# A change to a kernel

A Trainium2 kernel in Tile. Each change is traced through the code before it is run; then its result is given, and at the end why.

## The inputs

From the reference program:

~~~python
D_MODEL = 1024
BATCH = 1
SEQ = 1024
DEPTH = 2
N_A_LAYERS = DEPTH // 2
N_B_LAYERS = DEPTH - N_A_LAYERS
SSM_GROUP = 16
SSM_GROUPS = D_MODEL // SSM_GROUP
SSM_STATE = 64
DT_MIN = 0.001
DT_MAX = 0.1
HEAD_DIM = 64
HEADS_PER_GROUP = D_MODEL // HEAD_DIM
DILATED_GROUPS = ((128, 1), (512, 4), (2048, 16))
N_DIL = len(DILATED_GROUPS)
BAND = DILATED_GROUPS[0][0] // DILATED_GROUPS[0][1]
MAX_DIL = max(d for _, d in DILATED_GROUPS)
ATT_WIDTH = N_DIL * HEADS_PER_GROUP * HEAD_DIM
MERGED_WIDTH = HEADS_PER_GROUP * HEAD_DIM
NEG_BIG = -1e30
REL_BUCKETS = 32
REL_MAX_DIST = 2048
D_FF = 2816
CONV_WIDTH = 3
DN_ALPHA = (2.0 * DEPTH) ** 0.25
DN_BETA = (8.0 * DEPTH) ** -0.25
LN_EPS = 1e-5
kernel_name = 'yoco_s5_dilated_attn_deepnorm_trunk'
~~~

The reference program's inputs, by name, type and shape:

~~~text
x: float32 [1, 1024, 1024]
s5_lam_re: float32 [1, 64, 64]
s5_lam_im: float32 [1, 64, 64]
s5_log_dt: float32 [1, 64]
s5_b_re: float32 [1, 64, 64, 16]
s5_b_im: float32 [1, 64, 64, 16]
s5_c_re: float32 [1, 64, 16, 64]
s5_c_im: float32 [1, 64, 16, 64]
s5_d: float32 [1, 64, 16]
s5_w_glu: float32 [1, 1024, 1024]
s5_b_glu: float32 [1, 1024]
s5_w_out: float32 [1, 1024, 1024]
attn_w_kv: float32 [1024, 6144]
attn_w_q: float32 [1, 1024, 3072]
attn_w_out: float32 [1, 1024, 1024]
rel_bias: float32 [32, 48]
ffn_w_up: float32 [2, 1024, 5632]
ffn_conv_w: float32 [2, 3, 5632]
ffn_conv_b: float32 [2, 5632]
ffn_w_down: float32 [2, 2816, 1024]
ln_gain: float32 [2, 2, 1024]
ln_bias: float32 [2, 2, 1024]
~~~

## The kernel

This version passes the check below. Parts that the changes do not touch are left out, as marked.

~~~python
import math
from contextlib import ExitStack
import numpy as np
import concourse.bass as bass
import concourse.tile as tile
from concourse import mybir
from concourse.bass import ds, ts
F32 = mybir.dt.float32
F32R = mybir.dt.float32r
I32 = mybir.dt.int32
AF = mybir.ActivationFunctionType
ALU = mybir.AluOpType
AX = mybir.AxisListType
PSUM = bass.MemoryType.PSUM
DRAM = bass.MemoryType.DRAM
P = 128
D = 1024
T = 1024
KT = 8
DFF = 2816
NF = DFF // P
ALPHA = (2.0 * 2) ** 0.25
# ... lines 23 to 25 left out
        self.net, self.pool, self.bufs = net, pool, bufs
    def tile(self, shape, dt, tag, name=None):
        bufs = self.bufs[tag] if tag in self.bufs else self.bufs["other"]
        return self.pool.tile(shape, dt, tag=tag, name=self.net.nm(name or tag), bufs=bufs)
class Net:
# ... lines 31 to 34 left out
    def pool(self, name, ctx=None, space=None, **bufs):
        kw = {} if space is None else {"space": space}
        p = (ctx or self.ctx).enter_context(self.tc.tile_pool(name=name, bufs=1, **kw))
        return Pool(self, p, bufs)
    def nm(self, s):
        self.n += 1
        return f"{s}_{self.n}"
    def persistent(self):
        nc, tc = self.nc, self.tc
        self.cp = self.pool("cp", other=1)
        self.ident = self.cp.tile([P, P], F32, "ident")
        self.lnT = self.cp.tile([P, 4, 2, KT], F32, "lnT")
        self.small = self.pool("small", other=3, fac=8)
    def load_persistent(self):
        self.nc.sync.dma_start(self.ident[:], self.a["ident"])
        self.nc.sync.dma_start(self.lnT[:], self.a["lnT"])
    def weight_pools(self, nw, nraw):
        self.rawp = self.pool("rawp", raw=nraw)
        self.wp = self.pool("wp", w=nw)
    def wload(self, src, pool=None, tag="w"):
        nc = self.nc
        pool = pool or self.wp
        raw = self.rawp.tile([P, D], F32, "raw", "raw")
        nc.sync.dma_start(raw[:], src)
        hi = pool.tile([P, D], F32R, tag, "wh")
        lo = pool.tile([P, D], F32R, tag, "wl")
        self.split(raw[:], hi[:], lo[:])
        return hi, lo
    def split(self, x, hi, lo, eng=None):
        nc = self.nc
        nc.scalar.copy(hi, x)
        (eng or nc.vector).tensor_tensor(out=lo, in0=x, in1=hi.bitcast(F32), op=ALU.subtract)
    def mm3(self, out, lh, ll, rh, rl, first, last):
        nc = self.nc
        nc.tensor.matmul(out, lh, rh, start=first, stop=False)
        nc.tensor.matmul(out, lh, rl, start=False, stop=False)
        nc.tensor.matmul(out, ll, rh, start=False, stop=last)
    def alloc_T(self, pool, name):
        return [[None] * 2 for _ in range(KT)]
    def type1(self, ps, w, xT, halves=(0, 1)):
        wh = w[0][:].rearrange("p (k c) -> p k c", k=KT)
        wl = w[1][:].rearrange("p (k c) -> p k c", k=KT)
        for hf in halves:
            o = ps[:, hf * 512 : hf * 512 + 512]
            for k in range(KT):
                x = xT[k][hf]
                self.mm3(o, wh[:, k, :], wl[:, k, :], x[:, 0, :], x[:, 1, :], k == 0, k == KT - 1)
    def ln_stats(self, acc):
        nc, sp = self.nc, self.small
        st = sp.tile([P, 2, 6], F32, "st")
        for h in range(2):
            nc.vector.bn_stats(out=st[:, h, :], in_=acc[:, h * 512 : h * 512 + 512])
# ... lines 87 to 100 left out
    def ln_apply(self, acc):
        mv, r = self.ln_stats(acc)
        self.nc.vector.tensor_scalar(
            out=acc[:], in0=acc[:], scalar1=mv[:, 0:1], scalar2=r[:], op0=ALU.subtract, op1=ALU.mult
        )
    def ln_affine(self, acc, gb, eng):
        eng.tensor_tensor(out=acc[:], in0=acc[:], in1=gb[0][:], op=ALU.mult)
        eng.tensor_tensor(out=acc[:], in0=acc[:], in1=gb[1][:], op=ALU.add)
    def ln_final(self, acc, gb, tt):
        nc = self.nc
        mv, r = self.ln_stats(acc)
        nc.vector.scalar_tensor_tensor(
            out=acc[:], in0=acc[:], scalar=mv[:, 0:1], in1=gb[0][:], op0=ALU.subtract, op1=ALU.mult
        )
        if tt < 6:
            nc.scalar.mul(acc[:], acc[:], r[:])
            nc.gpsimd.tensor_tensor(out=acc[:], in0=acc[:], in1=gb[1][:], op=ALU.add)
        else:
            nc.vector.scalar_tensor_tensor(
                out=acc[:], in0=acc[:], scalar=r[:], in1=gb[1][:], op0=ALU.mult, op1=ALU.add
            )
    def load_gb(self, pool, i, tag="x"):
        r = []
        for j in range(2):
            t = pool.tile([P, D], F32, tag, "gb")
            self.nc.sync.dma_start(t[:], self.a["ln"][i, j : j + 1, :].broadcast_to([P, D]))
            r.append(t)
# ... lines 128 to 226 stand in the diff
    oh = np.zeros((64, NG, LB), np.float32)
    for g, dil in enumerate((1, 4, 16)):
        for j in range(LB):
            d = 255 - j
            if g < 2:
                ok, dist = 0 <= d <= 128, d * dil
            else:
                ok, dist = d >= 0 and d % 4 == 0, d * 4
            if ok:
                oh[t5_bucket(dist), g, j] = 1.0
            else:
                oh[32, g, j] = 1.0
    return oh
def t5_bucket(dist):
    exact = 16
    if dist < exact:
        return int(dist)
    dd = np.float32(max(dist, 1))
    large = exact + int(np.array(np.log(dd / exact) / math.log(2048 / exact) * (32 - exact)).astype(np.int64))
    return min(large, 31)
def attn_bias_rows(net, pool, ps1):
    nc, a = net.nc, net.a
# ... lines 249 to 253 left out
    net.brow = net.dp.tile([NG, 16, LB], F32, name="brow")
    for g in range(NG):
        raw = pool.tile([P, 2, 512], F32, "s", "oh")
        nc.sync.dma_start(raw[0:64, 0, 0:LB], a["onehot"][:, g])
        ps = ps1.tile([P, 512], F32, "t", "bps")
        nc.tensor.matmul(ps[0:32, 0:LB], rb[:, g, :], raw[0:64, 0, 0:LB], start=True, stop=True)
        nc.scalar.copy(raw[0:16, 1, 0:LB], ps[0:16, 0:LB])
        nc.sync.dma_start(net.brow[g], raw[0:16, 1, 0:LB])
def attn_bias(net):
    net.bscr = []
    for g in range(NG):
        scr = net.dp.tile([16, P, LB], F32, name=f"bscr{g}")
        net.nc.gpsimd.dma_start(scr[:], net.brow[g].unsqueeze(1).broadcast_to([16, P, LB]))
        net.bscr.append(scr)
def skew(scr, h0, q0, qstep, nq):
    ap = scr[:]
    off = ap.offset + h0 * P * LB + q0 * (LB - 1) + 127
    return bass.AP(ap.tensor, off, [[qstep * (LB - 1), nq], [P * LB, 2], [1, 256]])
def tok_cols(xh, g, j):
    if g == 0:
        q = (j % 4) * P
        return slice(q, q + P)
    return slice(j // 2, 512, 4)
def tile_half(g, j):
    return j // 4 if g == 0 else j % 2
def value_tile(net, blk, j, hT, ws, ps, st):
    nc, g = net.nc, blk // 2
    hf = tile_half(g, j)
    for k in range(KT):
        x = hT[k][hf]
        cols = tok_cols(x, g, j)
        wh, wl = (w[:, (k % 2) * 512 : (k % 2) * 512 + 512] for w in ws[k // 2])
        net.mm3(ps, x[:, 0, cols], x[:, 1, cols], wh, wl, k == 0, k == KT - 1)
    (nc.scalar.copy if j % 2 else nc.vector.tensor_copy)(st.rearrange("p a b -> p (a b)"), ps)
    h0 = 4 * (blk % 2)
    nc.sync.dma_start(net.vscr[g, h0 : h0 + 4, :, j, :].rearrange("h p c -> p h c"), st)
def values_first(net, hT, pool):
    net.vscr = net.dp.tile([NG, 8, P, 8, P], F32, name="vscr")
    ws = [net.wload(net.a["w_v"][0, i], **({"pool": pool, "tag": "x"} if i > 1 else {})) for i in range(4)]
    for j in range(4):
        ps = net.psp.tile([P, T], F32, "mm", "v0")
        st = pool.tile([P, 8, P], F32, "x", "vs")
        value_tile(net, 0, j, hT, ws, ps[:, 0:512], st[:, 0:4])
    return ws[:2]
def attention(net, hT, ap, ws):
    nc = net.nc
    net.evn = 0
    for blk in range(2 * NG):
        if blk:
            ws = [net.wload(net.a["w_v"][blk, i], **({"pool": ap, "tag": "q"} if i < 3 else {})) for i in range(4)]
        else:
            ws = ws + [net.wload(net.a["w_v"][0, i], pool=ap, tag="q") for i in (2, 3)]
        for j in range(8) if blk else range(4, 8):
            ps = net.psA.tile([P, 512], F32, "mm", "v")
            st = ap.tile([P, 4, P], F32, "pt", "vs")
            value_tile(net, blk, j, hT, ws, ps[:], st[:])
    net.oscr = net.dp.tile([8, P, T], F32, name="oscr")
    nxt = Pair(net, 0, hT, ap)
    nxt.proj(0)
    for hp in range(8):
# ... lines 314 to 318 left out
        if hp < 7:
            nxt = Pair(net, hp + 1, hT, ap)
            nxt.proj(0)
        oT = pair.output()
    row = [[net.xp.tile([P, 2, 512], F32R, "x", "gT") for k in range(KT)] for _ in range(2)]
    for k in range(KT):
        if k < 7:
            raw = net.rawp.tile([P, T], F32, "raw", "oraw")
            nc.sync.dma_start(raw[:], net.oscr[k])
        else:
            raw = oT
        for hf in range(2):
            x = row[hf][k]
            net.split(raw[:, hf * 512 : hf * 512 + 512], x[:, 0, :], x[:, 1, :], nc.gpsimd if k < 7 else nc.vector)
    return [[row[hf][k] for hf in range(2)] for k in range(KT)]
def proj(net, w, hT, g, isq, ap):
    nc = net.nc
    wh = w[0][:].rearrange("p (k c) -> p k c", k=KT)
    wl = w[1][:].rearrange("p (k c) -> p k c", k=KT)
    X = [ap.tile([P, T], F32R, "q", "qs") for _ in range(2)]
    kl = None if isq else [ap.tile([P, T], F32R, "q", "kl") for _ in range(2)]
    for hf in range(2):
        sl = slice(hf * 512, hf * 512 + 512)
        ps = net.psA.tile([P, 512], F32, "mm", "qk")
        for k in range(KT):
            x = hT[k][hf]
            net.mm3(ps[:], wh[:, k, :], wl[:, k, :], x[:, 0, :], x[:, 1, :], k == 0, k == KT - 1)
        hi, lo = (ap.tile([P, 512], F32R, "qt", n) for n in ("qh", "ql"))
        def view(t, src):
            if g == 0 and not isq:
                return t
            if g == 0:
                return t.rearrange("p (n i r) -> p n r i" if src else "p (n r i) -> p n r i", n=4, r=4)
            return t.rearrange("p (q r) -> p r q" if src else "p (r q) -> p r q", r=4)
        i, h_, l_ = view(ps[:], True), view(hi[:], False), view(lo[:], False)
        if isq:
            nc.scalar.copy(h_, i)
            nc.vector.tensor_tensor(out=l_, in0=i, in1=h_.bitcast(F32), op=ALU.subtract)
        else:
            nc.scalar.mul(h_, i, 0.125)
            nc.vector.scalar_tensor_tensor(
                out=l_, in0=i, scalar=0.125, in1=h_.bitcast(F32), op0=ALU.mult, op1=ALU.subtract
            )
        for h in range(2):
            r = slice(64 * h, 64 * h + 64)
            for c in range(2):
                o = slice(64 * c, 64 * c + 64)
                if isq:
                    nc.sync.dma_start(X[h][o, sl].bitcast(F32), (lo if c else hi)[r].bitcast(F32))
                else:
                    nc.sync.dma_start(X[h][o, sl].bitcast(F32), hi[r].bitcast(F32))
                    nc.sync.dma_start(kl[h][o, sl].bitcast(F32), lo[r].bitcast(F32))
    return X, kl
class Pair:
    def __init__(self, net, hp, hT, ap):
        nc = net.nc
        self.net, self.hp, self.hT, self.ap = net, hp, hT, ap
# ... lines 376 to 381 left out
    def proj(self, g):
        net, hp = self.net, self.hp
        self.qk[g] = [
            proj(net, net.wload(net.a[w][hp, g]), self.hT, g, w == "w_q", self.ap) for w in ("w_q", "w_k")
        ]
    def scores(self, g):
        net, nc, ap, sp, bt = self.net, self.net.nc, self.ap, self.net.asp, self.bt
        if g == 0:
            self.p1 = [ap.tile([P, 8, 256], F32, "p1", "p1") for _ in range(2)]
            self.p4 = [ap.tile([P, 4, 768], F32, "p4", "p4") for _ in range(2)]
# ... lines 392 to 394 left out
        p1, p4, st1, mg = self.p1, self.p4, self.st1, self.mg
        q, k = self.qk[g]
        def ttr(out, s, b, m):
            nc.vector.tensor_tensor_reduce(
                out=out, in0=s, in1=b, scale=1.0, scalar=-3.0e38, op0=ALU.add, op1=ALU.max, accum_out=m
# ... lines 400 to 408 left out
        for h in range(2):
            if g == 0:
                for j in range(4):
                    ps = net.psS.tile([P, 512], F32, "s", "s")
                    for t in range(2):
                        n = 2 * j + t
                        lo = 128 if n == 0 else 0
                        o = ps[:, 256 * t + lo : 256 * t + 256]
                        smm(o, h, slice(n * P, n * P + P), slice((n - 1) * P + lo, n * P + P))
                    for t in range(2):
                        n = 2 * j + t
                        lo = 128 if n == 0 else 0
                        ttr(p1[h][:, n, lo:], ps[:, 256 * t + lo : 256 * t + 256], bt[:, 0, h, lo:], st1[:, h, 0, n : n + 1])
                nm = sp.tile([P, 8], F32, "nm1", "nm1")
                nc.vector.tensor_scalar(out=nm[:], in0=st1[:, h, 0], scalar1=-1.0, scalar2=None, op0=ALU.mult)
                for n in range(8):
                    x = p1[h][:, n, 128 if n == 0 else 0 :]
                    nc.scalar.activation(x, x, AF.Exp, bias=nm[:, n : n + 1], accum_out=st1[:, h, 1, n : n + 1])
            else:
                ps = net.psS.tile([P, 512], F32, "s", "s")
                for r in range(4):
                    sl = slice(r * P, r * P + P)
                    smm(ps[:, r * P : r * P + P], h, sl, sl)
                for r in range(4):
                    ttr(p4[h][:, r, (g - 1) * P : g * P], ps[:, r * P : r * P + P], bt[:, g, h, P:], mg[:, g - 1, h, 2 * r : 2 * r + 1])
                for j in range(2):
                    ps = net.psS.tile([P, 512], F32, "s", "s")
                    for t in range(2):
                        r = 2 * j + t
                        smm(ps[:, t * 256 : t * 256 + 256], h, slice(512 + r * P, 640 + r * P), r)
                    for t in range(2):
                        r = 2 * j + t
                        ttr(p4[h][:, r, g * 256 : g * 256 + 256], ps[:, t * 256 : t * 256 + 256], bt[:, g, h, :], mg[:, g - 1, h, 2 * r + 1 : 2 * r + 2])
                if g == 2 and self.hp == 7:
                    self.exps(h)
    def exps(self, h):
        nc, sp, p4, st4 = self.net.nc, self.net.asp, self.p4[h], self.st4[:, h]
# ... lines 446 to 448 left out
        for c, x in self.tiles4(h):
            nc.scalar.activation(x, x, AF.Exp, bias=nm[:, c : c + 1], accum_out=st4[:, 1, c : c + 1])
    def tiles4(self, h):
        p4 = self.p4[h]
        return [(2 * r + n, p4[:, r, 256:768] if n else p4[:, r, 0:256]) for r in range(4) for n in range(2)]
    def exchange(self, st, n, a, b):
        net, nc = self.net, self.net.nc
# ... lines 456 to 460 left out
        ps = net.psS.tile([P, 512], F32, "s", "x")
# ... lines 462 to 465 left out
    def softmax(self):
# ... lines 467 to 470 left out
        ps = self.exchange(st4[:].rearrange("p h s c -> p (h s c)"), 4, "r", "n")
        for r in range(4):
            R = slice(32 * r, 32 * r + 32)
# ... lines 474 to 478 left out
        for i, s in enumerate((st1, x)):
            nc.vector.tensor_tensor(out=e[:, i], in0=s[:, :, 0], in1=M[:], op=ALU.subtract)
        nc.scalar.activation(e[:], e[:], AF.Exp)
        for i, s in enumerate((st1, x)):
# ... lines 483 to 488 left out
        ps = self.exchange(g[:].rearrange("p h c -> p (h c)"), 2, "n", "a")
        f1 = t([2, 8], "f1")
        nc.vector.tensor_tensor(out=f1[:], in0=e[:, 0], in1=M[:], op=ALU.mult)
        for a in range(4):
            A = slice(32 * a, 32 * a + 32)
            nc.vector.tensor_copy(
                f4[A].rearrange("p h (r n) -> p h r n", r=4), ps[A, :, :, :, a]
# ... lines 496 to 507 left out
    def output(self):
        net, nc, ap, p1, p4 = self.net, self.net.nc, self.ap, self.p1, self.p4
# ... lines 510 to 518 left out
        def transposed(blocks):
            n = len(blocks) * P
            ps = net.psT.tile([P, 512], F32, "s", "t")
            for i, b in enumerate(blocks):
                nc.tensor.transpose(ps[:, i * P : i * P + P], b, net.ident[:])
            t = ap.tile([P, 512], F32, "pt", "pt")
            net.evn += 1
            (nc.scalar.copy if net.evn % 2 else nc.vector.tensor_copy)(t[:, :n], ps[:, :n])
            return t
        def pv(o, pieces):
# ... lines 529 to 534 left out
        for b0, b1 in ((0, 2), (4, 6), (1, 3), (5, 7)):
# ... lines 536 to 543 left out
            for i, b in enumerate((b0, b1)):
                v = V[0][:, b, :]
                c = i * 256
                st, last = b in (0, 4), b in (3, 7)
# ... lines 548 to 581 left out
    net.psA = net.pool("psA", ctx, PSUM, mm=2)
    net.psS = net.pool("psS", ctx, PSUM, s=4)
    net.psT = net.psS
    net.psO = net.pool("psO", ctx, PSUM, o=1)
    net.asp = net.pool("asp", ctx, eye4=1, mask4=1, bd=1, x1=1, y=1, g4=1, other=2)
    net.eye4 = net.asp.tile([P, P], F32, "eye4")
    net.mask4 = net.asp.tile([P, 4], F32, "mask4")
# ... lines 589 to 595 left out
def half_pi_parts():
    r, parts = math.pi / 2, []
    for _ in range(3):
# ... lines 599 to 603 left out
class S5:
    def __init__(self, net, sp, cs, psv, ps1):
        self.net, self.nc = net, net.nc
# ... lines 607 to 609 left out
    def ts(self, x, s1, op0, s2=None, op1=None, e=None):
# ... lines 611 to 615 left out
    def tt(self, x, y, op, e=None):
        o = self.t()
        (e or self.nc.vector).tensor_tensor(out=o[:], in0=x[:], in1=y[:], op=op)
        return o
# ... lines 620 to 628 left out
        return self.ts(self.ts(x, s, ALU.mult, MAGIC, ALU.add, e), MAGIC, ALU.subtract, e=e)
# ... lines 630 to 640 left out
    def together(*gens):
        res, left = [None] * len(gens), list(enumerate(gens))
# ... lines 643 to 672 left out
    def g_sincos(self, th):
# ... lines 674 to 696 left out
        s1 = self.stt(na, 1.0, ALU.add, s, ALU.mult); yield
        s2 = self.tt(s, sq, ALU.mult); yield
        c1 = self.stt(na, 1.0, ALU.add, c, ALU.mult); yield
        c2 = self.tt(c, sq, ALU.mult); yield
# ... lines 701 to 727 left out
    def load_params(self):
# ... lines 729 to 733 left out
        raw = self.s("braw")
# ... lines 735 to 743 left out
    def params(self):
        net, nc, cs = self.net, self.nc, self.cs
        ld, lr, li = self.par
# ... lines 747 to 769 left out
        self.tmp[e2] = [rt[:, i] for i in range(2)]
# ... lines 771 to 781 left out
        self.co, _ = self.together(self.g_coeff(sn, cn, mag, lr, li, rd), self.g_powers(self.pw, 4, e))
        self.npi = cs.tile([P, 32, 9], F32, "npi")
        nc.scalar.mul(self.npi[:], self.pw[:, 1], -1.0)
        self.raw, self.bb = self.bb, [cs.tile([P, 32, 16], F32, f"nb{n}") for n in "ri"]
        self.inputs(0, 8)
    def inputs(self, m0, m1):
        e, ms, sh = self.nc.vector, slice(m0, m1), [P, m1 - m0, 16]
        t = [x[:, : 16 * sh[1]].rearrange("p (m c) -> p m c", c=16) for x in self.big[0]]
        raw, nb = [x[:, ms] for x in self.raw], [x[:, ms] for x in self.bb]
# ... lines 791 to 820 left out
    def g_cmul(self, o, x, y, t, eng, conj=False):
        e = eng.tensor_tensor
        sh = [P, 2] + list(x.shape[2:])
        yr, yi = ((y[:, 0], y[:, 1]) if not isinstance(y, list) else y)
        e(out=t[0], in0=x, in1=yr.unsqueeze(1).broadcast_to(sh), op=ALU.mult); yield
        e(out=t[1], in0=x, in1=yi.unsqueeze(1).broadcast_to(sh), op=ALU.mult); yield
        e(out=o[:, 0], in0=t[0][:, 0], in1=t[1][:, 1], op=ALU.add if conj else ALU.subtract); yield
        e(out=o[:, 1], in0=t[0][:, 1], in1=t[1][:, 0], op=ALU.subtract if conj else ALU.add); yield
    def g_cmulp(self, o, x, y, t, eng):
# ... lines 830 to 832 left out
        e(out=o[0], in0=t[0], in1=t[1], op=ALU.subtract); yield
# ... lines 834 to 845 left out
    def st_c0(self, j):
        S, ps_ = self.S[j], slice(4 * j, 4 * j + 4)
        S["W3"] = [self.sp.tile([P, 4, 9, 16], F32, "w3") for _ in range(2)]
        bz = self.bz[j % 2]
        for i in range(2):
            self.nc.scalar.copy(S["W3"][i][:, :, 0], self.cc[i][:, ps_, :])
            for g in range(2):
                s = slice(64 * g, 64 * g + 64)
                self.nc.scalar.copy(bz[s, i, :, g, :], self.bb[i][s, 4 * j : 4 * j + 4, :])
    def st_w3(self, j, eng):
        ps_ = slice(4 * j, 4 * j + 4)
        pk = [self.pw[:, i, ps_, 1:].unsqueeze(3).broadcast_to([P, 4, 8, 16]) for i in range(2)]
        ck = [w[:, ps_, :].unsqueeze(2).broadcast_to([P, 4, 8, 16]) for w in self.cc]
        t3 = self.big[0 if eng is self.nc.vector else 1]
        t3 = [t[:, :512].rearrange("p (m k c) -> p m k c", m=4, k=8) for t in t3]
        self.cmulp([w[:, :, 1:] for w in self.S[j]["W3"]], ck, pk, t3, eng)
    def st_ra(self, j, eng):
        S, ps_ = self.S[j], slice(4 * j, 4 * j + 4)
# ... lines 864 to 866 left out
        t = self.big[0 if eng is self.nc.vector else 1]
# ... lines 868 to 870 left out
    def st_rq(self, j):
        S = self.S[j]
# ... lines 873 to 877 left out
    def st_rb(self, j, eng):
        S, q = self.S[j], self.S[j]["q"]
        r = S["R"][:].rearrange("p i (m a c) -> p i m a c", m=4, a=2)
        eng.tensor_tensor(out=r[:, 0, :, 1], in0=q[:, 0, 0], in1=q[:, 1, 1], op=ALU.subtract)
        eng.tensor_tensor(out=r[:, 1, :, 1], in0=q[:, 0, 1], in1=q[:, 1, 0], op=ALU.add)
    def st_r8(self, j):
        nc, ps_ = self.nc, slice(4 * j, 4 * j + 4)
# ... lines 885 to 887 left out
        nc.scalar.copy(r8v[:, :, 1:], self.r8[:, ps_].unsqueeze(2).broadcast_to([P, 4, P - 1]))
        self.S[j]["r8"] = r8
    def st_wt(self, j):
        net, nc, ps_, S = self.net, self.nc, slice(4 * j, 4 * j + 4), self.S[j]
# ... lines 892 to 894 left out
        x = [[None, None] for _ in range(2)]
# ... lines 896 to 901 left out
    def st_w1(self, j):
        net, nc, S = self.net, self.nc, self.S[j]
        x = S["wt"]
        W1 = self.s("W1")
        for i in range(2):
            ps = self.ps1.tile([P, 512], F32, "t", "w1")
            for m in range(4):
                for n in range(2):
                    nc.tensor.matmul(
                        ps[:, m * P : m * P + P], x[i][n][:, m * P : m * P + P],
                        (self.neg if n and not i else net.ident)[:], start=(n == 0), stop=(n == 1),
                    )
            nc.scalar.copy(W1[:, i], ps[:])
        S["W1"] = W1
    def st_w2(self, j):
        nc, S = self.nc, self.S[j]
        ps = self.ps1.tile([P, 512], F32, "t", "mr")
# ... lines 919 to 926 left out
        nc.scalar.copy(ms[:], ps[:, 0:P])
# ... lines 928 to 940 left out
    def st_v(self, j):
        S = self.S[j]
        ps = self.psv.tile([P, 2, 512], F32, "v")
# ... lines 944 to 964 left out
    def st_y(self, j):
        nc, S = self.nc, self.S[j]
        Y = self.sp.tile([P, 1024], F32, "Y")
        ps = self.psv.tile([P, 2, 512], F32, "v", "y")
        for q in range(4):
# ... lines 970 to 974 left out
            for i in range(2):
                for h in range(2):
                    r = slice(64 * h, 64 * h + 64)
# ... lines 978 to 988 left out
    def st_t(self, j):
        net, nc, S = self.net, self.nc, self.S[j]
        S["o"] = [self.xp.tile([P, 2, 512], F32R, "x", "yT") for _ in range(2)]
        S["p"] = []
        for b in range(2):
            ps = self.ps1.tile([P, 512], F32, "t", "yt")
            for q in range(4):
                t = 4 * b + q
                nc.tensor.transpose(ps[:, q * P : q * P + P], S["Y"][:, t * P : t * P + P], net.ident[:])
            S["p"].append(ps)
            for hf in range(2):
                hi, _, src = self.halves(S, b, hf)
                nc.scalar.copy(hi, src)
    def halves(self, S, b, hf):
        src = S["p"][b][:].rearrange("p (t c) -> p c t", t=4)[:, 64 * hf : 64 * hf + 64, :]
        x = S["o"][hf]
        hi, lo = (x[:, i, :].rearrange("p (c t) -> p c t", t=8)[:, :, 4 * b : 4 * b + 4] for i in range(2))
        return hi, lo, src
    def st_lo(self, j):
        S = self.S[j]
        for b in range(2):
            for hf in range(2):
                hi, lo, src = self.halves(S, b, hf)
                self.nc.vector.tensor_tensor(out=lo, in0=src, in1=hi.bitcast(F32), op=ALU.subtract)
    def run(self, xp, hT):
        nc, tc = self.nc, self.net.tc
        self.xp = xp
        self.S = [{} for _ in range(8)]
        self.big = [[self.sp.tile([P, n], F32, f"tmp{e}{i}") for i in range(2)] for e, n in enumerate((1024, 512))]
        self.tmp = {nc.vector: [self.sp.tile([P, 1024], F32, "Y", "tmp2")[:] for _ in range(2)]}
        self.z = self.net.dp.tile([8 * P, 256], F32, name="z")
# ... lines 1020 to 1022 left out
        for j in range(8):
            hT[j] = self.S[j]["o"]
# ... lines 1025 to 1063 left out
            if n:
                self.st_wt(n)
                self.st_w1(n)
            if n:
                self.st_r8(n)
                self.st_rq(n)
                self.st_c0(n)
                self.st_w3(n, pool)
                self.st_rb(n, pool)
            if j:
                on(self.st_scan, j)
            on(self.st_lo, j - 2)
            on(self.st_y, j - 1)
            if j:
                on(self.st_v, j + 1)
            on(self.st_w2, j + 1)
def glu(net, yT, pool, gp):
    nc, a = net.nc, net.a
    bg = net.cp.tile([P, KT], F32, "bglu")
    nc.sync.dma_start(bg[:], a["b_glu"])
    gT = []
    for f in range(KT):
# ... lines 1086 to 1094 stand in the diff
            y = yT[f][hf]
            nc.vector.tensor_tensor(out=t[:, sl], in0=y[:, 0, :].bitcast(F32), in1=y[:, 1, :].bitcast(F32), op=ALU.add)
            nc.vector.tensor_tensor(out=t[:, sl], in0=t[:, sl], in1=s[:, sl], op=ALU.mult)
            g = gp.tile([P, 2, 512], F32R, "y", "gT")
            net.split(t[:, sl], g[:, 0, :], g[:, 1, :])
# ... lines 1100 to 1106 stand in the diff
        for tt in tts:
            accs.append(accp.tile([P, D], F32, "acc"))
            load(accs[tt], tt)
        pss = [net.psp.tile([P, D], F32, "mm", "wo") for _ in tts]
        for k in range(KT):
            wh, wl = net.wload(w[k])
            for tt, ps in zip(tts, pss):
                g, q = gT[k][tt // 4], tt % 4
                lh, ll = (g[:, i, q * P : q * P + P] for i in range(2))
                for h in range(2):
                    sl = slice(h * 512, h * 512 + 512)
                    net.mm3(ps[:, sl], lh, ll, wh[:, sl], wl[:, sl], k == 0, k == KT - 1)
        for tt, ps in zip(tts, pss):
            nc.vector.scalar_tensor_tensor(
# ... lines 1121 to 1126 stand in the diff
def program(tc, a, out):
    nc = tc.nc
    with ExitStack() as ctx:
        net = Net(tc, ctx, a, out)
        net.persistent()
        net.dp = ctx.enter_context(tc.tile_pool(name="dp", bufs=1, space=DRAM))
        xp = net.xp = net.pool("xp", x=16)
        yT = [[None, None] for _ in range(KT)]
        with ExitStack() as c:
            cs = net.pool("s5c", c, c32=31, other=1)
            sp = net.pool("s5", c, s=11, w3=8, w2=3, u=3, Y=2, ms=2, r8=2, rq=1, other=1)
            psv, ps1 = net.pool("psv", c, PSUM, v=2), net.pool("ps1", c, PSUM, t=4)
            s5 = S5(net, sp, cs, psv, ps1)
            s5.load_params()
            attn_bias_rows(net, sp, ps1)
            s5.run(xp, yT)
        net.weight_pools(4, 2)
        h1 = net.dp.tile([T, D], F32, name="h1")
        for l in range(2):
            if l == 1:
# ... lines 1147 to 1165 stand in the diff
                    else:
                        gb = net.load_gb(gp, 1, "y")
# ... lines 1168 to 1198 stand in the diff
def layout(i):
    g = lambda n: np.asarray(i[n])
    o = {}
    x = g("x")[0]
    o["x"] = x
    o["u"] = x.reshape(P, 8, 64, 16)[:, ::-1].transpose(1, 3, 2, 0).reshape(P, 64 * P)
    pl = lambda v: v.reshape(32, 2, 64).transpose(1, 2, 0).reshape(P, 32)
    o["lam_re"], o["lam_im"] = pl(g("s5_lam_re")[0]), pl(g("s5_lam_im")[0])
    o["log_dt"] = pl(np.broadcast_to(g("s5_log_dt")[0][:, None], (64, 64)))
    mat = lambda v: v.reshape(32, 2, 64, 16).transpose(1, 2, 0, 3).reshape(P, 32, 16)
    o["b_re"], o["b_im"] = mat(g("s5_b_re")[0]), mat(g("s5_b_im")[0])
    o["c_re"], o["c_im"] = (mat(g(n)[0].transpose(0, 2, 1)) for n in ("s5_c_re", "s5_c_im"))
    o["d_skip"] = g("s5_d")[0].reshape(8, P).T
    o["b_glu"] = g("s5_b_glu")[0].reshape(KT, P).T
    o["w_glu"] = feature_tiles(g("s5_w_glu")[0])
    o["w_out0"] = g("s5_w_out")[0].reshape(KT, P, D)
    o["w_out1"] = g("attn_w_out")[0].reshape(KT, P, D)
    kv = g("attn_w_kv")
    qk = lambda w: feature_tiles(w).reshape(NG, 8, P, D).transpose(1, 0, 2, 3)
    o["w_q"], o["w_k"] = qk(g("attn_w_q")[0]), qk(kv[:, : NG * D])
    o["w_v"] = kv[:, NG * D :].reshape(4, 2, P, 6, 512).transpose(3, 0, 2, 1, 4).reshape(6, 4, P, D)
    o["rel_bias"] = g("rel_bias")
    o["w_up"] = np.stack([feature_tiles(w) for w in g("ffn_w_up")])
    o["w_down"] = g("ffn_w_down").reshape(2, NF, P, D)
    cw = np.concatenate([g("ffn_conv_w"), g("ffn_conv_b")[:, None]], axis=1)
    o["convT"] = cw.reshape(2, 4, 2 * NF, P).transpose(0, 3, 1, 2)
    ln = np.stack([g("ln_gain").reshape(4, D), g("ln_bias").reshape(4, D)], axis=1)
    o["ln"] = ln
    o["lnT"] = ln.reshape(4, 2, KT, P).transpose(3, 0, 1, 2)
    o["ident"] = np.eye(P, dtype=np.float32)
# ... lines 1229 to 1233 left out
def kernel(**inputs):
# ... lines 1235 to 1242 left out
    out = nc.dram_tensor("out", (T, D), F32, kind="ExternalOutput").ap()
# ... lines 1244 to 1246 left out
    return r.results[0]["out"].reshape(1, T, D)
~~~

## The check

Each version is built for the chip and then run in the instruction-level simulator with its race detector on. The run must end, and the outputs must be finite and agree with the reference within bounds. A version can fail by a data race, a semaphore race, a deadlock, NaN or inf, wrong values, a read of memory that it has not written, or a refusal by the build. The simulator fills memory that was never written with NaN and refuses most reads of bytes that still belong to an earlier tile. Tile gives a tile its slot at its first write; tiles of one tag take their slots in the order in which the code first writes them, while other ready work may be reordered; a deadlock over slots is found when the kernel is built.

## Change 1, to the kernel above

~~~diff
--- before.py
+++ after.py
@@ -128,99 +128,194 @@
         return r
     def to_T(self, accs, hf, li, xp, tmp):
         nc = self.nc
-        res = []
+        res, parts = [], []
         for k in range(KT):
-            ps = self.psp.tile([P, 512], F32, "tp")
-            for q in range(4):
-                nc.tensor.transpose(ps[:, q * P : q * P + P], accs[4 * hf + q][:, k * P : k * P + P], self.ident[:])
             x = xp.tile([P, 2, 512], F32R, "x", "hT")
             if k % 2 == 0:
-                two = tmp[0].tile([P, 2, 512], F32, tmp[1], "tmp")
+                two = tmp.tile([P, 2, 512], F32, "t", "tmp")
             t = two[:, k % 2, :]
-            gain, bias = (self.lnT[:, li, i, k : k + 1] for i in range(2))
-            if k % 2:
-                nc.vector.tensor_scalar(out=t, in0=ps[:], scalar1=gain, scalar2=bias, op0=ALU.mult, op1=ALU.add)
-            else:
-                nc.scalar.activation(t, ps[:], AF.Identity, bias=bias, scale=gain)
+            self.turn(accs, hf, li, k, t, k % 2)
             self.split(t, x[:, 0, :], x[:, 1, :])
             res.append(x)
-        return res
-    def ffn(self, l, accs, hT, xp, wd_pool, first_half, after):
+            parts.append(t)
+        return res, parts
+    def turn(self, accs, hf, li, k, t, on_vector):
         nc = self.nc
-        CH = 2
-        a = self.a
+        ps = self.psp.tile([P, 512], F32, self.tp)
+        for q in range(4):
+            nc.tensor.transpose(ps[:, q * P : q * P + P], accs[4 * hf + q][:, k * P : k * P + P], self.ident[:])
+        gain, bias = (self.lnT[:, li, i, k : k + 1] for i in range(2))
+        if on_vector:
+            nc.vector.tensor_scalar(out=t, in0=ps[:], scalar1=gain, scalar2=bias, op0=ALU.mult, op1=ALU.add)
+        else:
+            nc.scalar.activation(t, ps[:], AF.Identity, bias=bias, scale=gain)
+    def ffn(self, l, accs, half0, xp, tm, fp, accp, hres, after):
+        nc, a = self.nc, self.a
         cw = self.cp.tile([P, 4, 2 * NF], F32, "cw")
         nc.sync.dma_start(cw[:], a["convT"][l])
+        scr = self.dp.tile([NF, P, 2, T], F32, name=f"vs{l}")
+        self.up(l, accs, half0, cw, scr, xp, tm, fp, accp)
+        self.down(l, cw, scr, xp, tm, fp, accp, hres, after)
+    def up(self, l, accs, half0, cw, scr, xp, tm, fp, accp):
+        nc, a = self.nc, self.a
+        sub, add = ALU.subtract, ALU.add
+        tt = nc.vector.tensor_tensor
+        bank = lambda n: self.psp.tile([P, 512], F32, "s", n)
+        x0, b0 = half0
+        B11, B21 = x0[:4], x0[4:]
+        def product(o, w, x):
+            wh, wl = (v.rearrange("p (k c) -> p k c", k=4) for v in w)
+            for k in range(4):
+                self.mm3(o, wh[:, k], wl[:, k], x[k][:, 0, :], x[k][:, 1, :], k == 0, k == 3)
+        def values(f, raw=None):
+            raw = raw or self.load_raw(a["w_up"][l, f])
+            hi, lo = (self.wp.tile([P, D], F32R, "w", n) for n in ("wh", "wl"))
+            self.split(raw[:], hi[:], lo[:])
+            return [(hi[:, i * 512 : i * 512 + 512], lo[:, i * 512 : i * 512 + 512]) for i in range(2)]
+        def first_product(A):
+            o, u = bank("pa"), accp.tile([P, 2, 512], F32, "acc", "u")
+            product(o[:], A[0], B11)
+            nc.scalar.copy(u[:, 0], o[:])
+            return u
         early = {}
-        def start(ft, halves=(0, 1)):
-            w = self.wload(a["w_up"][l, ft])
-            ps = self.psp.tile([P, T], F32, "mm", "up")
-            self.type1(ps, w, hT, halves)
-            return w, ps
-        def up(f):
-            u = []
-            for s in range(2):
-                ft = f + s * NF
-                if ft in early:
-                    w, ps = early[ft]
-                    self.type1(ps, w, hT, (1,))
-                else:
-                    w, ps = start(ft)
-                t = xp.tile([P, T], F32, "x", "u")
-                tf = t[:]
-                nc.scalar.activation(
-                    tf, ps[:], AF.Identity, bias=cw[:, 3, ft : ft + 1], scale=cw[:, 0, ft : ft + 1]
+        for f in range(2):
+            A = values(f)
+            u, p2 = first_product(A), bank("p2")
+            product(p2[:], A[1], B21)
+            early[f] = A, u, p2
+        def part(pool, tag, x):
+            t = pool.tile([P, 2, 512], F32R, tag, "xc")
+            self.split(x, t[:, 0], t[:, 1])
+            return t
+        B22, T1, T2, T3, T4 = [], [], [], [], []
+        tmp = [fp.tile([P, 1028], F32, "ws", "b12") for _ in range(4)]
+        b12, b22 = ([tmp[i + j // 2][:, j % 2 * 512 : j % 2 * 512 + 512] for j in range(4)] for i in (0, 2))
+        for j in range(4):
+            self.turn(accs, 1, 2 * l, j, b12[j], j % 2)
+            tt(out=b0[j], in0=b12[j], in1=b0[j], op=sub)
+            T1.append(part(xp, "x", b0[j]))
+        for j in range(4):
+            self.turn(accs, 1, 2 * l, 4 + j, b22[j], j % 2)
+            B22.append(part(xp, "x", b22[j]))
+            tt(out=b12[j], in0=b22[j], in1=b12[j], op=sub)
+            T3.append(part(fp, "xc", b12[j]))
+            tt(out=b22[j], in0=b0[j], in1=b22[j], op=sub)
+            T2.append(part(fp, "xc", b22[j]))
+            tt(out=b0[4 + j], in0=b0[4 + j], in1=b22[j], op=add)
+            T4.append(part(fp, "xc", b0[4 + j]))
+        for f in range(NF):
+            rv, rg = self.load_raw(a["w_up"][l, f]), self.load_raw(a["w_up"][l, f + NF])
+            v1, v2, g1, g2 = rv[:, :512], rv[:, 512:], rg[:, :512], rg[:, 512:]
+            s = [tm.tile([P, 2, 512], F32, "t", "s") for _ in range(2)]
+            s1, s2, s3, s4 = (s[i][:, j] for i in range(2) for j in range(2))
+            def piece(x):
+                t = fp.tile([P, 1028], F32R, "ws", "wc")
+                self.split(x, t[:, :512], t[:, 512:1024])
+                return t[:, :512], t[:, 512:1024]
+            if f in early:
+                A, u, p2 = early[f]
+            else:
+                A, p2 = values(f, rv), None
+                u = first_product(A)
+            yv, yg = (accp.tile([P, T], F32, "acc", n) for n in ("yv", "yg"))
+            p1, u2, u3, w = u[:, 0], u[:, 1], yg[:, :512], yv[:, 512:]
+            p3, p4, p5, p6, p7 = (bank(f"p{i}") for i in range(3, 8))
+            tt(out=s1, in0=g1, in1=g2, op=add)
+            tt(out=s2, in0=s1, in1=v1, op=add)
+            product(p6[:], piece(s2), T2)
+            tt(out=u2, in0=p6[:], in1=p1, op=add)
+            tt(out=s3, in0=v1, in1=g1, op=add)
+            product(p7[:], piece(s3), T3)
+            tt(out=u3, in0=p7[:], in1=u2, op=add)
+            product(p5[:], piece(s1), T1)
+            tt(out=yg[:, 512:], in0=p5[:], in1=u3, op=sub)
+            tt(out=w, in0=u2, in1=p5[:], op=sub)
+            if p2 is None:
+                p2 = bank("p2")
+                product(p2[:], A[1], B21)
+            tt(out=yv[:, :512], in0=p2[:], in1=p1, op=add)
+            product(p4[:], piece(g2), T4)
+            tt(out=yg[:, :512], in0=p4[:], in1=u3, op=sub)
+            tt(out=s4, in0=s2, in1=v2, op=add)
+            product(p3[:], piece(s4), B22)
+            tt(out=w, in0=p3[:], in1=w, op=add)
+            nc.sync.dma_start(scr[f, :, 0, :], yv[:])
+            ft = f + NF
+            t = accp.tile([P, T], F32, "acc", "cv")
+            nc.scalar.activation(t[:], yg[:], AF.Identity, bias=cw[:, 3, ft : ft + 1], scale=cw[:, 0, ft : ft + 1])
+            for d in (1, 2):
+                nc.vector.scalar_tensor_tensor(
+                    out=t[:, d:], in0=yg[:, : T - d], scalar=cw[:, d, ft : ft + 1], in1=t[:, d:],
+                    op0=ALU.mult, op1=ALU.add,
                 )
+            nc.scalar.activation(t[:], t[:], AF.Silu)
+            nc.sync.dma_start(scr[f, :, 1, :], t[:])
+    def load_raw(self, src):
+        raw = self.rawp.tile([P, D], F32, "raw", "raw")
+        self.nc.sync.dma_start(raw[:], src)
+        return raw
+    def down(self, l, cw, scr, xp, tm, fp, accp, hres, after):
+        nc, a = self.nc, self.a
+        gb = self.load_gb(fp, 2 * l, "xc")
+        W = []
+        LAST = 4
+        for hf in range(2):
+            c0 = hf * 512
+            tts = range(4 * hf, 4 * hf + 4)
+            accs, ps = [], []
+            for t in tts:
+                acc = accp.tile([P, D], F32, "acc", "acc")
+                nc.sync.dma_start(acc[:], hres[t * P : t * P + P, :])
+                self.ln_affine(acc, gb, nc.gpsimd)
+                accs.append(acc)
+                ps.append([self.psp.tile([P, 512], F32, "s", "dn") for _ in range(2)])
+            def mms(i, f, w, x):
+                ah, al = (x[:, j, i * P : i * P + P] for j in range(2))
+                for (l_, wi) in ((ah, 0), (ah, 1), (al, 0)):
+                    for h in range(2):
+                        nc.tensor.matmul(
+                            ps[i][h][:], l_, w[wi][:, h * 512 : h * 512 + 512],
+                            start=(f == 0 and l_ is ah and wi == 0), stop=(f == NF - 1 and l_ is al),
+                        )
+            def finish(i):
+                for h in range(2):
+                    y = accs[i][:, h * 512 : h * 512 + 512]
+                    nc.vector.scalar_tensor_tensor(
+                        out=y, in0=y, scalar=ALPHA, in1=ps[i][h][:], op0=ALU.mult, op1=ALU.add
+                    )
+                after(tts[i], accs[i])
+            kept = []
+            for f in range(NF):
+                if not hf:
+                    W.append(xp.tile([P, D], F32, "x", "wd") if f < 16 else fp.tile([P, D], F32, "xc", "wd"))
+                    nc.sync.dma_start(W[f][:], a["w_down"][l, f])
+                vs = fp.tile([P, 1028], F32, "ws", "vs")
+                m = 2 * hf
+                nc.sync.dma_start(vs[:, 2 - m : 514], scr[f, :, 0, c0 - m : c0 + 512])
+                nc.sync.dma_start(vs[:, 514:1026], scr[f, :, 1, c0 : c0 + 512])
+                late = hf and f >= NF - LAST
+                w = [(xp if late else self.wp).tile([P, D], F32R, "x" if late else "w", n) for n in ("wh", "wl")]
+                self.split(W[f][:], w[0][:], w[1][:])
+                x = (fp if late else tm).tile([P, 2, 512], F32R, "xc" if late else "t", "ax")
+                t = accp.tile([P, D], F32, "acc", "cv")[:, :512]
+                nc.scalar.activation(t, vs[:, 2:514], AF.Identity, bias=cw[:, 3, f : f + 1], scale=cw[:, 0, f : f + 1])
                 for d in (1, 2):
+                    o = 0 if hf else d
                     nc.vector.scalar_tensor_tensor(
-                        out=tf[:, d:], in0=ps[:, : T - d], scalar=cw[:, d, ft : ft + 1], in1=tf[:, d:],
+                        out=t[:, o:], in0=vs[:, 2 + o - d : 514 - d], scalar=cw[:, d, f : f + 1], in1=t[:, o:],
                         op0=ALU.mult, op1=ALU.add,
                     )
-                u.append(t)
-            vf, gf = u[0][:], u[1][:]
-            nc.scalar.activation(gf, gf, AF.Silu)
-            nc.vector.tensor_tensor(out=vf, in0=vf, in1=gf, op=ALU.mult)
-            hi = xp.tile([P, T], F32R, "x", "ah")
-            lo = xp.tile([P, T], F32R, "x", "al")
-            self.split(vf, hi[:], lo[:])
-            return hi, lo
-        def load_down(c, pool, tag):
-            return [self.wload(a["w_down"][l, f], pool=pool, tag=tag) for f in c]
-        def down(ws, aT, first, last):
-            for tt in range(8):
-                ps = self.psp.tile([P, D], F32, "mm", "dn")
-                sl = slice(tt * P, tt * P + P)
-                for i, (w, x) in enumerate(zip(ws, aT)):
-                    ah, al = x[0][:, sl], x[1][:, sl]
-                    for (l_, wi) in ((ah, 0), (ah, 1), (al, 0)):
-                        for h in range(2):
-                            nc.tensor.matmul(
-                                ps[:, h * 512 : h * 512 + 512], l_, w[wi][:, h * 512 : h * 512 + 512],
-                                start=(i == 0 and l_ is ah and wi == 0),
-                                stop=(i == len(ws) - 1 and l_ is al),
-                            )
-                if first:
-                    nc.vector.scalar_tensor_tensor(
-                        out=accs[tt][:], in0=accs[tt][:], scalar=ALPHA, in1=ps[:], op0=ALU.mult, op1=ALU.add
-                    )
+                nc.vector.tensor_tensor(out=t, in0=t, in1=vs[:, 514:1026], op=ALU.mult)
+                self.split(t, x[:, 0], x[:, 1])
+                if late:
+                    kept.append((f, w, x))
                 else:
-                    nc.vector.tensor_tensor(out=accs[tt][:], in0=accs[tt][:], in1=ps[:], op=ALU.add)
-                if last:
-                    after(tt)
-        for ft in (0, NF, 1):
-            early[ft] = start(ft, (0,))
-        first_half()
-        prev = None
-        nch = NF // CH
-        for i in range(nch):
-            c = list(range(i * CH, i * CH + CH))
-            aT = [up(f) for f in c]
-            if i == nch - 1:
-                ws = load_down(prev[0], wd_pool, "wd") + load_down(c, self.xp, "x")
-                down(ws, prev[1] + aT, first=False, last=True)
-            elif prev:
-                down(load_down(prev[0], wd_pool, "wd"), prev[1], first=(i == 1), last=False)
-            prev = (c, aT)
+                    for i in range(4):
+                        mms(i, f, w, x)
+            for i in range(4):
+                for k in kept:
+                    mms(i, *k)
+                finish(i)
 NG = 3
 LB = 384
 def bias_onehot():
@@ -1086,9 +1181,9 @@
         w = net.wload(a["w_glu"][f])
         ps = net.psp.tile([P, T], F32, "mm", "z")
         net.type1(ps, w, yT)
-        s = pool.tile([P, T], F32, "sig")
+        s = pool.tile([P, T], F32, "t", "sig")
         nc.scalar.activation(s[:], ps[:], AF.Sigmoid, bias=bg[:, f : f + 1])
-        t = pool.tile([P, T], F32, "sig", "gy")
+        t = pool.tile([P, T], F32, "t", "gy")
         row = []
         for hf in range(2):
             sl = slice(hf * 512, hf * 512 + 512)
@@ -1100,7 +1195,7 @@
             row.append(g)
         gT.append(row)
     return gT
-def out_proj(net, w, gT, load, accp, middle):
+def out_proj(net, w, gT, load, accp, hres, middle):
     nc = net.nc
     accs = []
     for tts in ((0, 1, 2), (3, 4, 5), (6, 7)):
@@ -1121,6 +1216,7 @@
                 out=accs[tt][:], in0=accs[tt][:], scalar=ALPHA, in1=ps[:], op0=ALU.mult, op1=ALU.add
             )
             net.ln_apply(accs[tt])
+            nc.sync.dma_start(hres[tt * P : tt * P + P, :], accs[tt][:])
         if 3 in tts:
             middle(accs)
     return accs
@@ -1147,19 +1243,16 @@
                 with ExitStack() as c:
                     gT = attention(net, hT, setup(net, c), V0)
             with ExitStack() as c:
-                net.psp = net.pool(f"ps{l}", c, PSUM, mm=3, tp=2)
-                accp = net.pool(f"acc{l}", c, acc=8)
-                hT = [[None, None] for _ in range(KT)]
-                def transposed(hf, li, tmp):
-                    for k, t in enumerate(net.to_T(accs, hf, li, xp, tmp)):
-                        hT[k][hf] = t
+                accp, tm = net.pool(f"acc{l}", c, acc=8), net.pool(f"tm{l}", c, t=4)
+                hres = net.dp.tile([T, D], F32, name=f"hres{l}")
+                half0 = []
                 with ExitStack() as c2:
-                    gp = net.pool(f"g{l}", c2, y=16, sig=2)
+                    net.psp, net.tp = net.pool(f"ps{l}", c2, PSUM, mm=3, tp=2), "tp"
+                    gp = net.pool(f"g{l}", c2, y=16)
                     def middle(accs):
-                        for k, t in enumerate(net.to_T(accs, 0, 2 * l, xp, (gp, "sig"))):
-                            hT[k][0] = t
+                        half0.extend(net.to_T(accs, 0, 2 * l, xp, tm))
                     if l == 0:
-                        gT = glu(net, yT, gp, gp)
+                        gT = glu(net, yT, tm, gp)
                         attn_bias(net)
                         def load(acc, tt):
                             nc.sync.dma_start(acc[:], a["x"][tt * P : tt * P + P, :])
@@ -1168,31 +1261,32 @@
                         def load(acc, tt):
                             nc.sync.dma_start(acc[:], h1[tt * P : tt * P + P, :])
                             net.ln_affine(acc, gb, nc.gpsimd)
-                    accs = out_proj(net, a["w_out0" if l == 0 else "w_out1"], gT, load, accp, middle)
+                    accs = out_proj(net, a["w_out0" if l == 0 else "w_out1"], gT, load, accp, hres, middle)
                 with ExitStack() as c2:
-                    fp = net.pool(f"f{l}", c2, x=14, wd=4)
-                    def first_half():
-                        if True:
-                            transposed(1, 2 * l, (fp, "x"))
-                        gb = net.load_gb(fp, 2 * l)
-                        for acc in accs:
-                            net.ln_affine(acc, gb, nc.gpsimd)
-                    def after(tt):
+                    net.psp, net.tp = net.pool(f"pf{l}", c2, PSUM, s=8), "s"
+                    fp = net.pool(f"f{l}", c2, xc=12, ws=5)
+                    done, early = [], []
+                    def after(tt, acc):
+                        done.append(acc)
                         if l == 0:
-                            net.ln_apply(accs[tt])
-                            nc.sync.dma_start(h1[tt * P : tt * P + P, :], accs[tt][:])
+                            net.ln_apply(acc)
+                            nc.sync.dma_start(h1[tt * P : tt * P + P, :], acc[:])
+                            if tt == 4:
+                                early.extend(net.to_T(done, 0, 1, xp, tm)[0])
                             return
                         if tt == 0:
-                            after.gb = net.load_gb(fp, 3)
-                        net.ln_final(accs[tt], after.gb, tt)
-                        nc.sync.dma_start(out[tt * P : tt * P + P, :], accs[tt][:])
-                    net.ffn(l, accs, hT, fp, fp, first_half, after)
-                    if l == 0:
-                        hT = [[None, None] for _ in range(KT)]
-                        transposed(0, 1, (fp, "x"))
+                            after.gb = net.load_gb(fp, 3, "xc")
+                        net.ln_final(acc, after.gb, tt)
+                        nc.sync.dma_start(out[tt * P : tt * P + P, :], acc[:])
+                    net.ffn(l, accs, half0, xp, tm, fp, accp, hres, after)
+                if l == 0:
+                    with ExitStack() as c2:
+                        net.psp, net.tp = net.pool("pv", c2, PSUM, mm=3, tp=2), "tp"
+                        fp = net.pool("fv", c2, x=14)
+                        hT = [[x, None] for x in early]
                         V0 = values_first(net, hT, fp)
-                        if True:
-                            transposed(1, 1, (fp, "x"))
+                        for k, t in enumerate(net.to_T(done, 1, 1, xp, tm)[0]):
+                            hT[k][1] = t
 def feature_tiles(w):
     k, n = w.shape
     return w.reshape(k // P, P, n // P, P).transpose(2, 1, 0, 3).reshape(n // P, P, k)
~~~

### Trace

1. The hunks, in order.
 - `to_T` now returns `res, parts` and takes `tmp` as a pool (tag "t"). Its transposes move into `turn`, with the bank tag in `self.tp`.
 - `ffn` becomes `up` plus `down`. DRAM `scr` is [22, P, 2, 1024]. `up` forms seven products per f, in PSUM tag "s". Its SBUF tags are "x" (xp), "xc" and "ws" (fp), "acc" (accp), "t" (tm), "w" and "raw". `down` runs two time halves with tiles in the same tags.
 - `glu` moves `sig`/`gy` to tag "t".
 - `out_proj` also stores each normalised tile to DRAM `hres`.
 - The main loop gets pools `tm` (t=4), `pf` (s=8), `f` (xc=12, ws=5), `pv` and `fv`. `accp` keeps acc=8. `after(tt, acc)` appends to `done` and calls `to_T(done, 0, 1, ...)` at `tt == 4`.

2. Is the seven-product algebra right, with `s2 = s1 + v1` where a minus might be expected? Take A = [[-v1,-v2],[g1,g2]] in the usual scheme. Then T1 = B12-B11, `b22 = b0 - b22` is T1-B22 (the negative of the usual T2), and T4 = B21+T1-B22. `u2 = p6 + p1` and `u3 = p7 + u2` are the negatives of the usual U2 and U3. `p5 - u3` gives C22 and `p4 - u3` gives C21. `u2 - p5` followed by `p3 + w` gives the negative of -(v·B) for the right half, which is +C12. `p2 + p1` is v1B11+v2B21. All four quadrants are right.

3. Convolution edges. In half 0, m = 0: `vs[:, 2:514]` is written with columns 0..511. Tap d writes `t[:, d:]` from `vs[:, 2 : 514 - d]`, so columns 0..1 of vs are not read. In half 1, m = 2: `vs[:, 0:514]` takes 510..1023, and tap d reads `vs[:, 2 - d : 514 - d]`. Nothing unwritten is read.

4. PSUM in `up`. Eight one-bank slots. `p2_0` and `p2_1` stay from the early phase, leaving six for `pa`, the eight `turn` tiles and f = 0's p6, p7, p5, p4, p3, each freed after its reads. From f = 2 on there are seven tiles per trip. Each `tt` has at most one PSUM input, which the Trainium skill's PSUM page requires of VectorE. This closes.

5. SBUF slots in `up`.
 - xp "x": 8 of `x0` + 4 T1 + 4 B22 = 16 of 16.
 - fp "xc": T2, T3, T4 = 12 of 12.
 - fp "ws": four `b12`/`b22` tiles, then `piece` tiles that free as their products finish.
 - tm "t": the four tiles behind `b0` end with T4, before `s` needs two per trip.
 - accp "acc": accs[0..3] are finished once half 0 is transposed and `hres` stored, so both early `u` tiles find slots. accs[4..7] end after the `turn` calls. Then u, yg, yv, cv make 4 per trip, plus at most one early `u`. This is below 8.
 - wp "w": early takes four tiles, whose products are all issued in the early phase, so they are free by f = 2.

6. Space while `f{l}` is open, in bytes per partition: xp 65536, rawp 8192, wp 16384, acc 32768, tm 16384, xc 49152, ws 5*4128 = 20640. The sum is 209056. The SBUF page of the Trainium skill gives about 208 KiB usable, leaving about 3,800. The visible `cp` tiles take 512 + 256 + 32 + 704 = 1504. The `small` tiles are a few bytes each, though some are in lines left out. It appears to fit.

7. `down`, half 0, l = 0. `gb` takes 2 "xc" and W[16..21] takes 6. W[0..15] fills all 16 "x" slots. The eight `ps` tiles fill the eight banks. In accp, four `acc` tiles are written by `nc.sync.dma_start(acc[:], hres[...])`, and each trip adds `t = accp.tile([P, D], F32, "acc", "cv")[:, :512]`. Four plus a rotating `cv` is within 8. At the end `finish(i)` runs `after(0..3)`, where `done.append(acc)` keeps these tiles and `h1` is stored.

8. When can done[0..3] release their slots? A tile's release depends on every accessor. Their last reader is the transposes of `early.extend(net.to_T(done, 0, 1, xp, tm)[0])`, guarded by `if tt == 4:`. `to_T` with hf = 0 reads `accs[4 * hf + q]`, that is done[0], done[1], done[2] and done[3]. With tt == 4 the call sits inside `finish(0)` of half 1. So the four tiles stay live through all of half 1's f loop.

9. accp in half 1, l = 0. Before the f loop, four new `acc` tiles get their first writes from `hres`. Live "acc" tiles: done[0..3] and the new four, 8 of 8. Trip f = 0 then needs a ninth slot for `cv`, first written by `nc.scalar.activation(t, vs[:, 2:514], ...)`.

10. Can any of the eight become free first?
 - The new `acc` tiles are read and written by `finish(i)`, whose input `ps[i][h]` ends with the matmul `stop=(f == NF - 1 and l_ is al)`. That matmul needs x of f = 21, split from its `cv`.
 - done[0..3] wait for `to_T`'s transposes. Could these move ahead of the f loop, since they do not read half 1's accumulators? They write PSUM tag "s", where half 1's eight `ps` tiles come earlier in first-write order and take all banks. The next bank frees only after `finish(0)` reads `ps[0]`, which again needs f = 21. Were the first trip's matmuls not yet placed, tag order would still put the eight `ps` first writes ahead of the `turn` bank, and they need x from the first `cv`.
 - Tag order in accp likewise puts the four new accumulators ahead of `cv`.
 So `cv` waits for done[0..3] or the new accumulators, and both wait for `cv`. The cycle closes on every schedule.

11. Does some other tag give the temporary room? `cv` names tag "acc" of `accp`, created as `net.pool(f"acc{l}", c, acc=8)`; no other tag supplies its slot. The late tiles themselves are well counted: 2 gb + 6 W + 4 `ax` = 12 "xc", and 8 late weights + 8 `early` = 16 "x". Those counts do not relieve accp.

12. Layer 1 would not meet this: its `after` ends with the `out` store, and no later `to_T` reads the first four tiles. The build schedules layer 0 too, so that gives no escape.

13. Weighing. The algebra, edges, banks and other tags hold, and space is tight but appears to fit. The certain fault is the ninth "acc" tile in layer 0's second half, while eight are held by tiles whose last use depends on it. The forecast is a slot deadlock, found when the kernel is built.

Verdict before the run: it deadlocks (chance of passing: 5 in 100).

### Result

The version deadlocked.

~~~text
DeadlockException: Deadlock detected!
Tile cw_3075_18485 (needed by I-18486, InstDMACopy from kernel.py::155) is waiting for a slot of tag 'cw' of pool 'cp' (bufs=1); all of that tag's slots are held by cw_539_3098.
Tile raw_1408_8338 (needed by I-8339, InstDMACopy from kernel.py::58) is waiting for a slot of tag 'raw' of pool 'rawp' (bufs=2); all of that tag's slots are held by raw_1402_8326, raw_1405_8332.
Tile vs_1269_7498 (needed by I-7499, InstDMACopy from kernel.py::294) is waiting for a slot of tag 'ws' of pool 'f0' (bufs=5); all of that tag's slots are held by vs_1244_7303, vs_1249_7342, vs_1254_7381, vs_1259_7420, vs_1264_7459.
Tile cv_1248_7311 (needed by I-7312, InstActivation from kernel.py::301) is waiting for a slot of tag 'acc' of pool 'acc0' (bufs=8); all of that tag's slots are held by acc_1060_6273, acc_1063_6279, acc_1066_6285, acc_1069_6291, acc_1232_7279, acc_1235_7285, acc_1238_7291, acc_1241_7297.
Tile wh_1255_7384 (needed by I-7386, InstTensorCopy from kernel.py::65) is waiting for a slot of tag 'w' of pool 'wp' (bufs=4); all of that tag's slots are held by wh_1245_7306, wh_1250_7345, wl_1246_7307, wl_1251_7346.
Tile wh_1340_8023 (needed by I-8025, InstTensorCopy from kernel.py::65) is waiting for a slot of tag 'x' of pool 'xp' (bufs=16); all of that tag's slots are held by wd_1084_6379, wd_1090_6420, wd_1096_6461, wd_1102_6502, wd_1108_6543, wd_1114_6584, wd_1120_6625, wd_1126_6666, wd_1132_6707, wd_1138_6748, wd_1144_6789, wd_1150_6830, wd_1156_6871, wd_1162_6912, wh_1335_8008, wl_1336_8009.
If the tiles on a line above must be live at the same time, raise bufs= for their tag or give some of them another tag.
  line 1338, in kernel: with tile.TileContext(nc, schedule_with_timeline_sim=True) as tc:
~~~

## Trying a fix

Steps 9 and 10 found this fault: `cv_1248_7311` is the ninth tile of tag 'acc' (bufs=8), `acc_1060` to `acc_1069` are `done[0..3]`, and `acc_1232` to `acc_1241` are half 1's accumulators. The repair moves `cv` to tag "t" of `tm`, which rotates.

~~~diff
--- before.py
+++ after.py
@@ -298,5 +298,5 @@
                 self.split(W[f][:], w[0][:], w[1][:])
                 x = (fp if late else tm).tile([P, 2, 512], F32R, "xc" if late else "t", "ax")
-                t = accp.tile([P, D], F32, "acc", "cv")[:, :512]
+                t = tm.tile([P, 512], F32, "t", "cv")[:]
                 nc.scalar.activation(t, vs[:, 2:514], AF.Identity, bias=cw[:, 3, f : f + 1], scale=cw[:, 0, f : f + 1])
                 for d in (1, 2):
~~~

Tag "t" has four slots and a trip needs at most `cv` and `ax`: `cv` frees after its split, `ax` after its matmuls, and no long-lived tile remains there. Tag "acc" then peaks at exactly eight, and no bytes are added. The late "x" and "xc" counts stay full but closed at 16 and 12. What remains is a fault the deadlock hid, such as the accuracy of the seven products or space in left-out lines. Chance of passing: 80 in 100.

The patched version passed the check.

The run confirms that the build finds no second deadlock and that values and space pass; the patched version was not run on a chip. The patch cures the fault for the check: nothing of the change is undone. It gives up some slack, since `cv` and `ax` now share four slots of "t".

## Why change 1 failed

The rule that decides comes from the code and the message: a slot frees only after its tile's last accessor, so a tile cannot get a slot of a tag while every slot is held by a tile whose last accessor waits for that same tile. Before the change, tag "acc" held only the eight `accs`, and `u` came from `ffn`'s parameter `xp`, for which the call passed `fp`.

On a chip. The build stops while the instructions are being ordered, so no program exists and nothing reaches a chip.

The trace in hindsight. Steps 8 to 10 decided it. Step 2 is false in "which is +C12": with its own A, whose first row is [-v1,-v2], C12 is -(v·B), and the code yields v·B, so minus C12. The quadrant is still right. The recounts hold: seven banks per trip, 12 "xc", 16 "x", and 209056 bytes for the pools. The pass of the patched version bears out that the algebra, convolution edges, banks and space hold in the check. Step 6 rested partly on left-out `small` tiles. No second fault showed.

To carry over. When a change keeps tiles for a later reader, count them together with every other tile of the same tag that is live before that reader. Where the next tile finds all slots held, check whether at least one holder's last accessor can run without it.
